# A change to a kernel

A Trainium2 kernel in Tile. Each change is traced through the code before it is run; then its result is given, and at the end why.

## The inputs

From the reference program:

~~~python
D_MODEL = 1024
BATCH = 1
SEQ = 1024
DEPTH = 2
HEAD_DIM = 64
ROT_DIM = HEAD_DIM // 4
ROPE_THETA = 500000.0
A_HEADS = (D_MODEL // 2) // (2 * HEAD_DIM)
B_HEADS = (D_MODEL // 2) // HEAD_DIM
KV_LORA = D_MODEL // 4
IDX_HEADS = 4
IDX_DIM = 64
TOPK_MAX = 256
QBLOCK = 128
C_WIDTH = D_MODEL // 2
CONV_W = 3
POOL_WINDOWS = (2, 4, 8, 16)
POOL_WIDTH = D_MODEL // 2
POOL_GROUP = POOL_WIDTH // len(POOL_WINDOWS)
MEM_LEN = 256
X_HEADS = 4
X_HEAD_DIM = D_MODEL // 8
D_FF = 4 * D_MODEL
EPS = 1e-6
N_EVEN = (DEPTH + 1) // 2
N_ODD = DEPTH // 2
EVEN_SPLITS = (A_HEADS * 2 * HEAD_DIM, A_HEADS * 2 * HEAD_DIM, A_HEADS * 2 * HEAD_DIM,
               B_HEADS * HEAD_DIM, KV_LORA, IDX_HEADS * IDX_DIM, IDX_DIM, IDX_HEADS)
EVEN_IN = sum(EVEN_SPLITS)
ODD_SPLITS = (C_WIDTH, C_WIDTH, C_WIDTH, POOL_WIDTH)
ODD_IN = sum(ODD_SPLITS)
kernel_name = 'hybrid_diff_dsa_conv_pool_trunk'
~~~

The reference program's inputs, by name, type and shape:

~~~text
x: float32 [1, 1024, 1024]
mem: float32 [1, 256, 1024]
positions: int32 [1, 1024]
g_mix: float32 [2, 1024]
g_xattn: float32 [2, 1024]
g_mem: float32 [2, 1024]
g_mlp: float32 [2, 1024]
wq_x: float32 [2, 1024, 512]
wkv_x: float32 [2, 1024, 1024]
gq_x: float32 [2, 128]
gk_x: float32 [2, 128]
wo_x: float32 [2, 512, 1024]
w_up: float32 [2, 1024, 4096]
w_down: float32 [2, 4096, 1024]
w_in_e: float32 [1, 1024, 2628]
gq_a: float32 [1, 64]
gk_a: float32 [1, 64]
lam_q1: float32 [1, 64]
lam_k1: float32 [1, 64]
lam_q2: float32 [1, 64]
lam_k2: float32 [1, 64]
g_sub_a: float32 [1, 128]
g_kv_b: float32 [1, 256]
w_kv_up_b: float32 [1, 256, 1024]
gq_b: float32 [1, 64]
gk_b: float32 [1, 64]
g_kidx: float32 [1, 64]
w_out_e: float32 [1, 1024, 1024]
w_in_o: float32 [1, 1024, 2048]
conv_w: float32 [1, 3, 512]
w_pool: float32 [1, 4, 128, 128]
pool_scale: float32 [1, 512]
w_out_o: float32 [1, 1024, 1024]
~~~

## The kernel

This version passes the check below. Parts that the changes do not touch are left out, as marked.

~~~python
from contextlib import ExitStack
import numpy as np
import concourse.bass as bass
import concourse.tile as tile
from concourse import mybir
from concourse.masks import make_identity
F32 = mybir.dt.float32
F32R = mybir.dt.float32r
BF = mybir.dt.bfloat16
I32 = mybir.dt.int32
AF = mybir.ActivationFunctionType
ALU = mybir.AluOpType
AX = mybir.AxisListType
PSUM = bass.MemoryType.PSUM
DRAM = bass.MemoryType.DRAM
P = 128
D = 1024
S = 1024
NC = D // P
NT = S // P
HW_ = 512
EPS = 1e-6
TOPK = 256
NEG = -1e30
BIG = 3.0e38
LAM_INIT = 0.8 - 0.6 * float(np.exp(-0.3 * 0))
INV = [float(v) for v in (np.float32(500000.0) ** (-np.arange(0, 16, 2, dtype=np.float32) / np.float32(16.0))).astype(np.float32)]
EXT = [max(256, (t + 1) * P) for t in range(NT)]
EOFF = [sum(EXT[:t]) for t in range(NT + 1)]
SOFF = [sum(EXT[2:t]) for t in range(2, NT + 1)]
def drain(gen):
    for _ in gen:
        pass
def weave(side, filler, each=None):
    owed = 0.0
    for want in side:
        owed += want if each is None else each
        while owed > 0:
            v = next(filler, None)
            if v is None:
                break
            owed -= v
def body(tc, x, mem, positions, g_mix, g_xattn, g_mem, g_mlp, wq_x, wkv_x, gq_x, gk_x,
         wo_x, w_up, w_down, w_in_e, gq_a, gk_a, lam_q1, lam_k1, lam_q2, lam_k2,
         g_sub_a, g_kv_b, w_kv_up_b, gq_b, gk_b, g_kidx, w_out_e, w_in_o, conv_w,
         w_pool, pool_scale, w_out_o, out, dbg=None):
    nc = tc.nc
    act = nc.scalar.activation
    V = nc.vector
    G = nc.gpsimd
    dbg = dbg or {}
    def tap(name, ap):
        if name in dbg:
            nc.gpsimd.dma_start(dbg[name], ap)
    top = ExitStack()
    def pool(name, space=None, st=top, bufs=1, **kw):
        if space is not None:
            kw["space"] = space
        return st.enter_context(tc.tile_pool(name=name, bufs=bufs, **kw))
    cp = pool("const")
    dr = pool("dram", DRAM)
    auxp = pool("aux")
    def aux(name, dt=F32):
        return auxp.tile([P, 1040], dt, name=name, tag="aux", bufs=8)
    nc.scalar.preload_act_table_set("natural_log_exp_and_others")
    ident = cp.tile([P, P], F32, name="ident")
    make_identity(nc, ident)
    ones_d = cp.tile([P, P], F32, name="ones_d")
    G.memset(ones_d, 1.0 / D)
    ones_h = cp.tile([P, P], F32, name="ones_h")
    G.memset(ones_h, 1.0 / P)
    epst = cp.tile([P, 1], F32, name="epst")
    G.memset(epst, EPS)
    grow = cp.tile([P, P], F32, name="grow")
    G.memset(grow, 0.0)
    gat = {}
    row = 0
    for nm, ap in (("g_mix", g_mix), ("g_xattn", g_xattn), ("g_mem", g_mem), ("g_mlp", g_mlp),
                   ("conv_w", conv_w.rearrange("o i c -> (o i) c")), ("pool_scale", pool_scale),
                   ("gq_x", gq_x), ("gk_x", gk_x), ("g_kv_b", g_kv_b), ("g_sub_a", g_sub_a)):
# ... lines 81 to 85 left out
    gcol = cp.tile([P, P], F32, name="gcol")
    def gc(nm, i):
        j = gat[nm] + i
        return gcol[:, j:j + 1]
    def split(src, H, L, scale=None, E=None):
        if scale is None:
            act(H, src, AF.Copy)
            (E or V).tensor_sub(L, src, H.bitcast(F32))
        else:
            act(H, src, AF.Copy, scale=scale)
            V.scalar_tensor_tensor(L, src, scale, H.bitcast(F32), op0=ALU.mult, op1=ALU.subtract)
    def zero(o, like):
        V.tensor_scalar(o, like, BIG, 0.0, op0=ALU.is_gt, op1=ALU.mult)
    def mm3(ps, a, b, first, last):
        (aH, aL), (bH, bL) = a, b
        nc.tensor.matmul(ps, aH, bH, start=first, stop=False)
        nc.tensor.matmul(ps, aH, bL, start=False, stop=False)
        nc.tensor.matmul(ps, aL, bH, start=False, stop=last)
    def newton(o, v, y, t, eps):
        V.scalar_tensor_tensor(t, v, eps, y, op0=ALU.add, op1=ALU.mult)
        V.scalar_tensor_tensor(t, t, -0.5, y, op0=ALU.mult, op1=ALU.mult)
        V.scalar_tensor_tensor(o, t, 1.5, y, op0=ALU.add, op1=ALU.mult)
    def rsqrt(o, ms, y, t, scale=1.0):
        if scale != 1.0:
            V.tensor_scalar(ms, ms, scale, None, op0=ALU.mult)
        act(y, ms, AF.Ln, bias=epst)
        act(y, y, AF.Exp, scale=-0.5)
        newton(o, ms, y, t, EPS)
    xTd = dr.tile([NC, P, S], F32, name="xTd")
    qkvd = dr.tile([S, 8, 3, P], F32, name="qkvd")
    mkvd = dr.tile([2, 2, P, 1024], F32, name="mkvd")
    def mk_w(st, n):
        wp = pool("wp", st=st)
        def wunit(src, a, b, name, E=None):
            raw = wp.tile([P, 1024], F32, name=name + "r", tag="wr", bufs=2)
            nc.sync.dma_start(raw[:, :a * b].rearrange("p (a b) -> p a b", a=a), src)
            H = wp.tile([P, 1024], F32R, name=name + "h", tag="wh", bufs=n)
            L = wp.tile([P, 1024], F32R, name=name + "l", tag="wl", bufs=n)
            split(raw[:, :a * b], H[:, :a * b], L[:, :a * b], E=E)
            return (H[:, :a * b].rearrange("p (a b) -> p a b", a=a),
                    L[:, :a * b].rearrange("p (a b) -> p a b", a=a))
        return wunit
    def kcols(w, c0, n):
        return w.rearrange("(c p) n -> p c n", p=P)[:, :, c0:c0 + n]
    att = ExitStack()
    ap_ = pool("att", st=att)
    bias = ap_.tile([P, EOFF[NT]], BF, name="bias")
    fq = ap_.tile([P, NT, 16], F32, name="fq")
    nfq = ap_.tile([P, NT, 16], F32, name="nfq")
    fk = ap_.tile([P, NT, 16], F32, name="fk")
    lam = ap_.tile([P, 1], F32, name="lam")
    tri = ap_.tile([P, 256], BF, name="tri")
    identb = ap_.tile([P, P], BF, name="identb")
    V.tensor_copy(identb, ident)
    G.memset(tri, 0.0)
    G.affine_select(tri[:, :P], tri[:, :P], pattern=[[-1, P]], compare_op=ALU.is_ge, fill=NEG, base=0,
# ... lines 142 to 149 left out
    psp = pool("ps1", PSUM, st=p1)
    wunit = mk_w(p1, 4)
    def mm(name):
        return psp.tile([P, 512], F32, name=name, tag="mm", bufs=8)
    def op(name):
        return opp.tile([P, HW_], F32R, name=name, tag="op", bufs=32)
    def tmp(name, dt=F32):
        return lp.tile([P, 512], dt, name=name, tag="tmp", bufs=4)
    def sm(name, shape):
        return lp.tile(shape, F32, name=name, tag=name)
    xs = []
    for t in range(NT):
        xt = aux(f"x{t}")
        nc.sync.dma_start(xt[:, :D], x[0, t * P:(t + 1) * P, :])
        xs.append(xt)
        if t == 3:
            widx = [wunit(kcols(w_in_e[0], 2304, 324)[:, k0:k1, :], k1 - k0, 324, "wi", V)
                    for k0, k1 in ((0, 3), (3, 6), (6, 8))]
    pg = mm("pg")
    nc.tensor.transpose(pg[:, :P], grow, ident)
    V.tensor_copy(gcol, pg[:, :P])
# ... lines 171 to 176 left out
    def prep_x(hf):
        for c in range(NC):
            ps = mm("xtp")
            for i in range(4):
                nc.tensor.transpose(ps[:, i * P:(i + 1) * P], xs[4 * hf + i][:, c * P:(c + 1) * P], ident)
            H, L = op("xgH"), op("xgL")
            split(ps, H, L, gc("g_mix", c))
            xg[hf][c] = (H, L)
            xc = tmp("xc")
            if c % 2:
                V.tensor_copy(xc, ps)
            else:
                act(xc, ps, AF.Copy)
            nc.sync.dma_start(xTd[c, :, hf * HW_:(hf + 1) * HW_], xc)
            yield 0.5
    def stat_x(hf):
        for t in range(4 * hf, 4 * hf + 4):
            jk = lp.tile([P, 1024], BF, name="junk", tag="junk", bufs=1)
            act(jk, xs[t][:, :D], AF.Square, accum_out=ssq[:, t:t + 1])
        sl = slice(4 * hf, 4 * hf + 4)
        rsqrt(r[:, sl], ssq[:, sl], ry[:, sl], rt[:, sl], 1.0 / D)
        V.tensor_scalar(r16[:, sl], r[:, sl], 1.0 / 16.0, None, op0=ALU.mult)
    drain(prep_x(0))
    stat_x(0)
    cosT = lp.tile([P, NT, 8], F32, name="cosT")
    sinT = lp.tile([P, NT, 8], F32, name="sinT")
    posi = lp.tile([P, NT], I32, name="posi")
# ... lines 204 to 206 left out
    ang = lp.tile([P, NT, 8], F32, name="ang", tag="qky", bufs=4)
    for i in range(8):
        V.tensor_scalar(ang[:, :, i], posf, INV[i], None, op0=ALU.mult)
    nn = lp.tile([P, NT, 8], F32, name="nn", tag="qky", bufs=4)
    rr = lp.tile([P, NT, 8], F32, name="rr", tag="qky", bufs=4)
# ... lines 212 to 215 left out
    MAGIC = 12582912.0
    V.tensor_scalar(nn, ang, float(1 / (2 * np.pi)), None, op0=ALU.mult)
    V.tensor_scalar(nn, nn, MAGIC, None, op0=ALU.add)
    V.tensor_scalar(nn, nn, MAGIC, None, op0=ALU.subtract)
    for cc, src in ((c1, ang), (c2, rr), (c3, rr), (c4, rr)):
        V.scalar_tensor_tensor(rr, nn, -cc, src, op0=ALU.mult, op1=ALU.add)
    V.tensor_scalar(rr, rr, 0.5, None, op0=ALU.mult)
    r2 = lp.tile([P, NT, 8], F32, name="r2", tag="qky", bufs=4)
    V.tensor_mul(r2, rr, rr)
    def horner(o, cs):
        V.tensor_scalar(o, r2, cs[-1], cs[-2], op0=ALU.mult, op1=ALU.add)
        for cc in cs[-3::-1]:
            V.tensor_mul(o, o, r2)
            V.tensor_scalar(o, o, cc, None, op0=ALU.add)
    fac = [1.0]
    for i in range(1, 16):
        fac.append(fac[-1] * i)
    horner(nn, [(-1.0) ** i / fac[2 * i + 1] for i in range(7)])
    V.tensor_mul(nn, nn, rr)
    horner(rr, [(-1.0) ** i / fac[2 * i] for i in range(8)])
    V.scalar_tensor_tensor(sinT, nn, 2.0, rr, op0=ALU.mult, op1=ALU.mult)
    V.scalar_tensor_tensor(cosT, nn, -2.0, nn, op0=ALU.mult, op1=ALU.mult)
    V.tensor_scalar(cosT, cosT, 1.0, None, op0=ALU.add)
    def grow_bc(ap, n, nm, **kw):
        t_ = lp.tile([P, n], F32, name=nm, **kw)
        nc.scalar.dma_start(t_, ap.to_broadcast([P, n]))
        return t_
    gqa = grow_bc(gq_a, 64, "gqa")
    gka = grow_bc(gk_a, 64, "gka")
    gqb = grow_bc(gq_b, 64, "gqb")
    gkb = grow_bc(gk_b, 64, "gkb")
# ... lines 247 to 258 left out
    V.tensor_scalar(lam, lam, LAM_INIT, None, op0=ALU.add)
    def rope(E, v, t0, nt, nh, tag):
# ... lines 261 to 267 left out
        else:
            ts_ = [lp.tile([P, n], F32, name=f"rp{i}", tag=f"rp{i}", bufs=2) for i in range(4)]
# ... lines 270 to 276 left out
    idxs = lp.tile([P, NT, 324], F32, name="idxs")
    def idx_proj(ts_):
        for t in ts_:
            ps = mm("pidx")
            hf, i = divmod(t, 4)
            sl = slice(i * P, (i + 1) * P)
            for c in range(NC):
                H, L = xg[hf][c]
                wH, wL = widx[c // 3]
                mm3(ps[:, :324], (H[:, sl], L[:, sl]), (wH[:, c % 3, :], wL[:, c % 3, :]), c == 0, c == NC - 1)
            act(idxs[:, t, :320], ps[:, :320], AF.Copy, scale=r[:, t:t + 1])
            act(idxs[:, t, 320:324], ps[:, 320:324], AF.Copy, scale=r16[:, t:t + 1])
            yield 3.3
# ... lines 290 to 297 left out
    def idx_fin(hf):
        sl = slice(4 * hf, 4 * hf + 4)
        kiv = idxs[:, sl, 256:320]
        ksq = tmp("ksq")[:, :256].rearrange("p (a b) -> p a b", a=4)
        act(ksq, kiv, AF.Square)
        V.tensor_reduce(ki_ms[:, sl], ksq, axis=AX.X, op=ALU.add)
        rsqrt(kf[:, sl], ki_ms[:, sl], ry[:, sl], rt[:, sl], 1.0 / 64)
        V.tensor_mul(kiv, kiv, kf[:, sl, None].to_broadcast([P, 4, 64]))
        V.tensor_mul(kiv, kiv, gki[:, None, :].to_broadcast([P, 4, 64]))
        rope(V, idxs[:, sl, :320].rearrange("p t (h e) -> p t h e", e=64), 4 * hf, 4, 5, "i")
        act(kis[:, sl, :64], kiv, AF.Copy)
        V.tensor_sub(kis[:, sl, 64:], kiv, kis[:, sl, :64].bitcast(F32))
    def kit(hf):
        ps = mm("kitp")
        for i in range(4):
            nc.tensor.transpose(ps[:, i * P:(i + 1) * P], kis[:, 4 * hf + i, :].bitcast(F32), ident)
        V.tensor_copy(kiT[:, hf * 512:(hf + 1) * 512], ps)
# ... lines 315 to 323 left out
    isc = lp.tile([P, SOFF[-1]], F32, name="isc")
    def iview(t):
        return isc[:, SOFF[t - 2]:SOFF[t - 2] + EXT[t]]
    NS = NT - 2
# ... lines 328 to 331 left out
    bits = lp.tile([P, NS], I32, name="bits")
    cand = lp.tile([P, NS], I32, name="cand")
    keep = lp.tile([P, NS], I32, name="keep")
# ... lines 335 to 339 left out
    def jnk():
        return lp.tile([P, 1024], BF, name="junk", tag="junk", bufs=1)
    DV = [i for i in range(NS) if i % 2]
    AC = [i for i in range(NS) if i % 2 == 0]
    COL = {i: k for k, i in enumerate(DV + AC)}
    ND = len(DV)
    jact = lp.tile([P, 896], BF, name="jact")
    kact = sm("kact", [P, NS])
    def topk():
        qTs = {}
        def q_prep(t):
            qs = lp.tile([P, 4, 192], F32R, name="qis", tag="qis", bufs=2)
            qv = idxs[:, t, :256].rearrange("p (h e) -> p h e", h=4)
            act(qs[:, :, 0:64], qv, AF.Copy)
            V.tensor_sub(qs[:, :, 64:128], qv, qs[:, :, 0:64].bitcast(F32))
            act(qs[:, :, 128:192], qv, AF.Copy)
            qTs[t] = (qs, aux("qiT", F32R))
        def q_tr(t):
            qs, qT = qTs[t]
            for j in range(2):
                ps = mm("qitp")
                for h in range(4):
                    nc.tensor.transpose(ps[:, h * P:(h + 1) * P], qs[:, h, 64 * j:64 * j + 128].bitcast(F32), ident)
                if j:
                    V.tensor_copy(qT[:, j * 512:(j + 1) * 512], ps)
                else:
                    act(qT[:, j * 512:(j + 1) * 512], ps, AF.Copy)
        q_prep(2)
        q_prep(3)
        yield 1.
        kit(1)
        q_tr(2)
        yield 1.
        for t in range(2, NT):
            i = t - 2
            qs, qT = qTs[t]
            ext = EXT[t]
            for k0 in range(0, ext, 512):
                kn = min(512, ext - k0)
                m0 = min(k0, ext - 256) if kn < 256 else k0
                mn = max(kn, 256)
                dst = iview(t)[:, k0:k0 + kn]
                for h in range(4):
                    ps = mm("isc")
                    for j in range(2):
                        nc.tensor.matmul(ps[:, :mn], qT[:, j * 512 + h * P:j * 512 + (h + 1) * P],
# ... lines 386 to 389 left out
                    if h == 0:
                        V.tensor_scalar(dst, rl[:, :kn], wi, None, op0=ALU.mult)
                    else:
                        V.scalar_tensor_tensor(dst, rl[:, :kn], wi, dst, op0=ALU.mult, op1=ALU.add)
                    if h == 1 and k0 == 0:
                        if t + 1 < NT:
                            q_tr(t + 1)
                        if t + 2 < NT:
                            q_prep(t + 2)
                    yield 0.6
            dg = iview(t)[:, t * P:(t + 1) * P]
            G.affine_select(dg, dg, pattern=[[-1, P]], compare_op=ALU.is_ge, fill=-BIG / 3, base=0,
                            channel_multiplier=1)
        tap("isc", isc)
        yield 1.
        for i in range(NS):
            c = COL[i]
# ... lines 407 to 409 left out
            G.memset(kact[:, c:c + 1], float(EXT[i + 2] + 1))
            yield 1.
        V.tensor_scalar(sgn, cnt, float(TOPK), None, op0=ALU.is_lt)
        V.tensor_mul(krow, sgn, kext)
        V.tensor_scalar(krow, krow, float(TOPK), None, op0=ALU.add)
        V.tensor_scalar(sgn, sgn, -2.0, 1.0, op0=ALU.mult, op1=ALU.add)
        V.scalar_tensor_tensor(kact, krow, -2.0, kact, op0=ALU.mult, op1=ALU.add)
        for i in range(NS):
            c = COL[i]
            E = G if i % 2 else V
            E.tensor_scalar(iview(i + 2), iview(i + 2), sgn[:, c:c + 1], 1.0, op0=ALU.mult, op1=ALU.mult)
            yield 0.6
        for b in range(30, -1, -1):
            V.tensor_scalar(cand, bits, 1 << b, None, op0=ALU.bitwise_or)
# ... lines 424 to 428 left out
            for i in DV:
                c = COL[i]
                V.tensor_scalar(jnk()[:, :EXT[i + 2]], iview(i + 2), cf_[:, c:c + 1], None,
                                op0=ALU.is_ge, op1=ALU.add, accum_out=cnt[:, c:c + 1])
            yield 4.2
            V.tensor_tensor(keep[:, :ND], cnt[:, :ND], krow[:, :ND], op=ALU.is_ge)
            V.tensor_tensor(keep[:, ND:], cnt[:, ND:], kact[:, ND:], op=ALU.is_le)
            V.copy_predicated(bits, keep, cand)
        thr = bits.bitcast(F32)
        for i in AC:
            c = COL[i]
            t = i + 2
            ext = EXT[t]
            far = aux("far")[:, :ext]
            V.tensor_scalar(far, iview(t), thr[:, c:c + 1], BIG, op0=ALU.is_lt, op1=ALU.mult)
            V.tensor_tensor_reduce(far, far, iview(t), op0=ALU.add, op1=ALU.min, scale=1.0, scalar=BIG,
                                   accum_out=xthr[:, c:c + 1])
            yield 1.5
        V.tensor_copy(xthr[:, :ND], thr[:, :ND])
        V.tensor_mul(xthr, xthr, sgn)
        for i in range(NS):
# ... lines 450 to 453 left out
            E = G if i % 2 else V
            E.tensor_scalar(v, v, sgn[:, c:c + 1], 1.0, op0=ALU.mult, op1=ALU.mult)
            yield 0.6
        for i in range(NS):
            t = i + 2
            c = COL[i]
            ext = EXT[t]
            v = iview(t)
            th = xthr[:, c:c + 1]
            gt = aux("gt")[:, :ext]
            eq = aux("eq")[:, :ext]
            cu = aux("cu")[:, :ext]
            V.tensor_scalar(gt, v, th, None, op0=ALU.is_gt, op1=ALU.add, accum_out=cnt[:, c:c + 1])
            V.tensor_scalar(eq, v, th, None, op0=ALU.is_equal)
            V.tensor_tensor_scan(cu, eq, eq, 0.0, op0=ALU.add, op1=ALU.bypass)
            yield 1.5
            V.tensor_scalar(need[:, c:c + 1], cnt[:, c:c + 1], -1.0, float(TOPK), op0=ALU.mult, op1=ALU.add)
            V.scalar_tensor_tensor(eq, cu, need[:, c:c + 1], eq, op0=ALU.is_le, op1=ALU.mult)
            V.scalar_tensor_tensor(gt, gt, -1.0, eq, op0=ALU.add, op1=ALU.add)
            yield 1.5
            act(bias[:, EOFF[t]:EOFF[t] + ext], gt, AF.Copy, scale=-NEG)
            yield 0.5
        tap("bias", bias)
    def w_in(c0, name):
        return lambda: [wunit(kcols(w_in_e[0], c0, 256)[:, 4 * i:4 * i + 4, :], 4, 256, name, G) for i in range(2)]
    def proj(w, name, evac):
        for t in range(NT):
            hf, i = divmod(t, 4)
            sl = slice(i * P, (i + 1) * P)
            ps = mm(name)[:, :256]
            for c in range(NC):
                H, L = xg[hf][c]
                wH, wL = w[c // 4]
                mm3(ps, (H[:, sl], L[:, sl]), (wH[:, c % 4, :], wL[:, c % 4, :]), c == 0, c == NC - 1)
            evac(ps, t)
            yield 2.6
    my = sm("my", [P, NT, 4])
    mt = sm("mt", [P, NT, 4])
    mf = sm("mf", [P, NT, 4])
    def qk_block(mmf, g, j, tabs, h0, scl):
        def run(w):
            ms = lp.tile([P, NT, 4], F32, name="msq", tag="msq", bufs=2)
            def evac(ps, t):
                pv = ps.rearrange("p (h e) -> p h e", h=4)
                sq = lp.tile([P, 4, 64], F32, name="sq", tag="sq", bufs=2)
                if scl:
                    act(sq, pv, AF.Square, scale=r[:, t:t + 1])
                else:
                    act(sq, pv, AF.Square)
                y = lp.tile([P, 4, 64], F32, name="qky", tag="qky", bufs=4)
                V.tensor_mul(y, pv, g[:, None, :].to_broadcast([P, 4, 64]))
                V.tensor_reduce(ms[:, t, :], sq, axis=AX.X, op=ALU.add)
                rope(G, y[:, None, :, :], t, 1, 4, "q")
                nc.sync.dma_start(qkvd[t * P:(t + 1) * P, h0 // 2:h0 // 2 + 2, j, :],
                                    y.rearrange("p (a b) e -> p a (b e)", a=2))
            yield from mmf(w, evac)
            rsqrt(mf, ms, my, mt, 1.0 / 64)
            for tab, k in tabs:
                if scl:
                    V.scalar_tensor_tensor(tab[:, :, h0:h0 + 4], mf, k, r[:, :, None].to_broadcast([P, NT, 4]),
                                           op0=ALU.mult, op1=ALU.mult)
                else:
                    V.tensor_scalar(tab[:, :, h0:h0 + 4], mf, k, None, op0=ALU.mult)
        return run
    def v_block(mmf, u0, scl):
        def run(w):
            def evac(ps, t):
                y = lp.tile([P, 256], F32, name="vy", tag="qky", bufs=4)
                if scl:
                    act(y, ps, AF.Copy, scale=r[:, t:t + 1])
                else:
                    act(y, ps, AF.Copy)
                nc.sync.dma_start(qkvd[t * P:(t + 1) * P, u0:u0 + 2, 2, :],
                                    y.rearrange("p (a b) -> p a b", a=2))
            yield from mmf(w, evac)
        return run
    cms = sm("cms", [P, NT])
    cf = sm("cf", [P, NT])
    cy = sm("cy", [P, NT])
    ct = sm("ct", [P, NT])
    ckT = []
    def ck_block(w):
        ckT.extend([(aux(f"ckH{i}", F32R), aux(f"ckL{i}", F32R)) for i in range(2)])
        todo = []
        def ck_tr():
            t, ck = todo.pop(0)
            ps2 = mm("cktp")
            for j in range(2):
                nc.tensor.transpose(ps2[:, j * P:(j + 1) * P], ck[:, j * P:(j + 1) * P], ident)
            for j in range(2):
                split(ps2[:, j * P:(j + 1) * P], ckT[j][0][:, t * P:(t + 1) * P],
                      ckT[j][1][:, t * P:(t + 1) * P], gc("g_kv_b", j))
        def evac(ps, t):
            ck = lp.tile([P, 256], F32, name="ck", tag="ck", bufs=2)
            act(ck, ps, AF.Copy, scale=r[:, t:t + 1])
            jk = lp.tile([P, 256], F32, name="ckj", tag="sq", bufs=2)
            act(jk, ck, AF.Square, accum_out=cms[:, t:t + 1])
            sl = slice(t, t + 1)
            rsqrt(cf[:, sl], cms[:, sl], cy[:, sl], ct[:, sl], 1.0 / 256)
            V.tensor_scalar(ck, ck, cf[:, sl], None, op0=ALU.mult)
            todo.append((t, ck))
            if t:
                ck_tr()
        yield from proj(w, "pck", evac)
        ck_tr()
    def w_kv(c0, name):
        return lambda: wunit(w_kv_up_b[0].rearrange("(c p) n -> p c n", p=P)[:, :, c0:c0 + 256], 2, 256, name, G)
    def kvproj(w, evac):
        for t in range(NT):
            sl = slice(t * P, (t + 1) * P)
            ps = mm("pkv")[:, :256]
            for j in range(2):
                mm3(ps, (ckT[j][0][:, sl], ckT[j][1][:, sl]), (w[0][:, j, :], w[1][:, j, :]), j == 0, j == 1)
            evac(ps, t)
            yield 0.65
    mnat = []
    def mem_load():
        for i in range(2):
            mt_ = aux(f"mem{i}")
            nc.sync.dma_start(mt_[:, :D], mem[0, i * P:(i + 1) * P, :])
            act(jnk(), mt_[:, :D], AF.Square, accum_out=cms[:, i:i + 1])
            mnat.append(mt_)
        rsqrt(cf[:, 0:2], cms[:, 0:2], cy[:, 0:2], ct[:, 0:2], 1.0 / D)
        for i in range(2):
            V.tensor_scalar(mnat[i][:, :D], mnat[i][:, :D], cf[:, i:i + 1], None, op0=ALU.mult)
    mos = [[], []]
    def mem_tr(l):
        mo = mos[l]
        for c in range(0, NC, 2):
            ps = mm("memtp")
            for d_ in range(2):
                for i in range(2):
                    nc.tensor.transpose(ps[:, (2 * d_ + i) * P:(2 * d_ + i + 1) * P],
                                        mnat[i][:, (c + d_) * P:(c + d_ + 1) * P], ident)
            H, L = op("mH"), op("mL")
            for d_ in range(2):
                s_ = slice(256 * d_, 256 * d_ + 256)
                split(ps[:, s_], H[:, s_], L[:, s_], gc("g_mem", l * NC + c + d_))
                mo.append((H[:, s_], L[:, s_]))
    def w_mk(l, h):
        return lambda: wunit(kcols(wkv_x[l], h * P, P), NC, P, "wk", G)
    def w_mv(l, n):
        return lambda: [wunit(kcols(wkv_x[l], 512 + n * 256, 256)[:, 4 * i:4 * i + 4, :], 4, 256, "wv", G)
                        for i in range(2)]
    mtail = []
    def mk_block(l, h):
        def run(w):
            if h == 0 and l == 0:
                mem_load()
                mem_tr(0)
            mo = mos[l]
            ps = mm("mk")[:, :256]
            for c in range(NC):
                mm3(ps, (w[0][:, c, :], w[1][:, c, :]), mo[c], c == 0, c == NC - 1)
            kk = lp.tile([P, 256], F32, name="mkk", tag="qky", bufs=4)
            sq = lp.tile([P, 256], F32, name="mks", tag="qky", bufs=4)
            act(kk, ps, AF.Copy)
            act(sq, ps, AF.Square)
            def tail():
                pm = mm("mkm")[:, :256]
                nc.tensor.matmul(pm, ones_h, sq, start=True, stop=True)
                y = tmp("mky")[:, :256]
                t2 = tmp("mkt")[:, :256]
                rsqrt(sq, pm, y, t2)
                V.scalar_tensor_tensor(kk, kk, gc("gk_x", l), sq, op0=ALU.mult, op1=ALU.mult)
                nc.sync.dma_start(mkvd[l, 0, :, h * 256:(h + 1) * 256], kk)
            while mtail:
                mtail.pop(0)()
            mtail.append(tail)
            yield 2.6
        return run
    def mv_block(l, n):
        def run(w):
            while mtail:
                mtail.pop(0)()
            if n == 1 and l == 0:
                mem_tr(1)
            mo = mos[l]
            for i in range(2):
                ps = mm("mv")[:, :256]
                for c in range(NC):
                    H, L = mo[c]
                    sl = slice(i * P, (i + 1) * P)
                    mm3(ps, (H[:, sl], L[:, sl]), (w[c // 4][0][:, c % 4, :], w[c // 4][1][:, c % 4, :]),
                        c == 0, c == NC - 1)
                vv = tmp("mvv")[:, :256]
                act(vv, ps, AF.Copy)
                nc.sync.dma_start(mkvd[l, 1, :, i * 512 + n * 256:i * 512 + (n + 1) * 256], vv)
                yield 2.6
        return run
    QT = [(fq, 0.125), (nfq, -0.125)]
    KT = [(fk, 1.0)]
    def pj(name):
        return lambda w, ev: proj(w, name, ev)
    blocks = []
    for u in range(2):
        blocks += [(w_in(u * 256, "qa"), qk_block(pj("pqa"), gqa, 0, QT, 4 * u, True)),
                   (w_in(512 + u * 256, "ka"), qk_block(pj("pka"), gka, 1, KT, 4 * u, True)),
                   (w_in(1024 + u * 256, "va"), v_block(pj("pva"), 2 * u, True))]
    blocks += [(w_in(2048, "ck"), ck_block)]
    for u in range(2):
        blocks += [(w_in(1536 + u * 256, "qb"), qk_block(pj("pqb"), gqb, 0, QT, 8 + 4 * u, True))]
    for u in range(2):
        blocks += [(w_kv(u * 256, "kb"), qk_block(kvproj, gkb, 1, KT, 8 + 4 * u, False)),
                   (w_kv(512 + u * 256, "vb"), v_block(kvproj, 4 + 2 * u, False))]
    for l in range(2):
        blocks += [(w_mk(l, h), mk_block(l, h)) for h in range(4)]
        blocks += [(w_mv(l, n), mv_block(l, n)) for n in range(2)]
    def all_blocks():
        w = blocks[0][0]()
        for n, (_, run) in enumerate(blocks):
            nw = blocks[n + 1][0]() if n + 1 < len(blocks) else None
            yield from run(w)
            w = nw
    ab = all_blocks()
    weave(topk(), ab)
    drain(ab)
    while mtail:
        mtail.pop(0)()
    tap("fq", fq)
    tap("fk", fk)
    p1.close()
    p2 = ExitStack()
    up = pool("p2", st=p2, reuse_waits="tile")
    psp2 = pool("ps2", PSUM, st=p2)
    def pm2(name):
        return psp2.tile([P, 512], F32, name=name, tag="mm", bufs=4)
    units = {}
    mix = []
    toks = []
    pairs_ = iter([(u, pr) for u in range(8) for pr in range(4)])
    def load():
        u, pr = next(pairs_, (None, None))
        if u is not None:
            tk = up.tile([P, 2, 3, P], F32, name="tok", tag="tok", bufs=3)
            nc.sync.dma_start(tk.rearrange("p t j e -> p t (j e)"),
                              qkvd[pr * 256:(pr + 1) * 256, u].rearrange("(t p) j e -> p t (j e)", p=P))
            toks.append(tk)
    load()
    load()
    def prep(u):
        isA = u < 4
        U = units[u] = dict(q={})
        U["k"] = [up.tile([P, S], F32R, name="kT", tag="kT", bufs=4) for _ in range(2)]
        vw = [P, NT, P] if isA else [P, NT, 4, 64]
        U["v"] = tuple(up.tile(vw, F32R, name=nm, tag=nm, bufs=2) for nm in ("vH", "vL"))
        for pr in range(4):
            tk = toks.pop(0)
            load()
            qv = tk[:, :, 0, :].rearrange("p t (h e) -> p t h e", h=2)
            kv = tk[:, :, 1, :].rearrange("p t (h e) -> p t h e", h=2)
            ks = up.tile([P, 2, 2, P], F32R, name="ks", tag="ks", bufs=2)
            G.tensor_mul(kv, kv, fk[:, 2 * pr:2 * pr + 2, 2 * u:2 * u + 2][:, :, :, None].to_broadcast([P, 2, 2, 64]))
            act(ks[:, :, :, 0:64], kv, AF.Copy)
            G.tensor_sub(ks[:, :, :, 64:128], kv, ks[:, :, :, 0:64].bitcast(F32))
            qs = up.tile([P, 2, 2, 192], F32R, name="qs", tag="qs", bufs=2)
            act(qs[:, :, :, 0:64], qv, AF.Copy)
# ... lines 711 to 713 left out
            vH, vL = U["v"]
            ts_ = slice(2 * pr, 2 * pr + 2)
            if isA:
                act(vH[:, ts_, :], vv, AF.Copy)
                V.tensor_sub(vL[:, ts_, :], vv, vH[:, ts_, :].bitcast(F32))
            else:
                v4 = vv.rearrange("p t (h e) -> p t h e", h=2)
                for q_ in (vH, vL):
                    zero(q_[:, ts_, 1:3, :], v4)
                act(vH[:, ts_, 0:4:3, :], v4, AF.Copy)
                V.tensor_sub(vL[:, ts_, 0:4:3, :], v4, vH[:, ts_, 0:4:3, :].bitcast(F32))
            yield
            ps = pm2("ktp")
            for c in range(2):
# ... lines 728 to 731 left out
            for i in range(2):
# ... lines 733 to 738 left out
                qT = up.tile([P, 4, P], F32R, name="qT", tag="qT", bufs=10)
                U["q"][t] = qT
                if i:
                    V.tensor_copy(qT.rearrange("p a b -> p (a b)"), ps)
                else:
                    act(qT.rearrange("p a b -> p (a b)"), ps, AF.Copy)
            yield
    steps = [(u, t) for u in range(8) for t in range(NT)]
    st_ = {}
    def scores(i, c):
# ... lines 749 to 751 left out
        if c == 0:
            st_[i] = dict(p=[], mx=up.tile([P, 2], F32, name="mx", tag="mx", bufs=4),
                          nb=up.tile([P, 2], F32, name="nb", tag="nb", bufs=4),
                          su=up.tile([P, 2], F32, name="su", tag="su", bufs=4), src=[])
        T = st_[i]
        ps = psp2.tile([P, 1024], F32, name="lg", tag="lg", bufs=2)
        qT, kT = units[u]["q"][t], units[u]["k"][c]
        for k0 in range(0, ext, 512):
# ... lines 760 to 764 left out
            if masked:
                w = 256 if t == 0 else P
                nc.tensor.matmul(ps[:, ext - w:ext], identb, tri[:, :w], start=False, stop=True)
        pt = up.tile([P, 1024], F32, name="p", tag="p", bufs=6)
        mx = T["mx"][:, c:c + 1]
        if isA:
            V.tensor_reduce(mx, ps[:, :ext], axis=AX.X, op=ALU.max)
            T["src"].append(ps)
        else:
            V.tensor_tensor_reduce(pt[:, :ext], ps[:, :ext], bias[:, EOFF[t]:EOFF[t] + ext], op0=ALU.add, op1=ALU.max,
                                   scale=1.0, scalar=-3e38, accum_out=mx)
            T["src"].append(pt)
        T["p"].append(pt)
        hd = 2 * u + c
        V.tensor_mul(T["nb"][:, c:c + 1], mx, nfq[:, t, hd:hd + 1])
    def exps(i, c):
        u, t = steps[i]
        T, ext, hd = st_[i], EXT[t], 2 * u + c
        act(T["p"][c][:, :ext], T["src"][c][:, :ext], AF.Exp, bias=T["nb"][:, c:c + 1], scale=fq[:, t, hd:hd + 1],
            accum_out=T["su"][:, c:c + 1])
    def norms(i):
        u, t = steps[i]
        T, ext = st_[i], EXT[t]
        ri = T["su"]
        V.reciprocal(ri, ri)
        p0, p1_ = T["p"]
        if u < 4:
            G.tensor_scalar(p0[:, :ext], p0[:, :ext], ri[:, 0:1], 1.0, op0=ALU.mult, op1=ALU.mult)
            V.tensor_scalar(ri[:, 1:2], ri[:, 1:2], lam, -1.0, op0=ALU.mult, op1=ALU.mult)
        else:
            for c, p_ in enumerate(T["p"]):
                G.tensor_scalar(p_[:, :ext], p_[:, :ext], ri[:, c:c + 1], 1.0, op0=ALU.mult, op1=ALU.mult)
    def combine(i):
        u, t = steps[i]
        T, ext = st_[i], EXT[t]
        if u < 4:
            p0, p1_ = T["p"]
            V.scalar_tensor_tensor(p0[:, :ext], p1_[:, :ext], T["su"][:, 1:2], p0[:, :ext],
                                   op0=ALU.mult, op1=ALU.add)
    PT = {}
    def groups(i):
        u, t = steps[i]
        return [(h, k0) for h in range(1 if u < 4 else 2) for k0 in range(0, t + 1, 4)]
    def transp(i, h, k0):
# ... lines 809 to 812 left out
        if key not in PT:
            PT[key] = tuple(up.tile([P, 4, 256], F32R, name=nm, tag="PT", bufs=12) for nm in ("PH", "PL"))
# ... lines 815 to 818 left out
        ps = pm2("ptp")
# ... lines 820 to 824 left out
    def values(i):
# ... lines 826 to 842 left out
        if isA:
            scr = up.tile([P, 3, 256], F32, name="scr", tag="tok", bufs=3)
            sq, y, t2 = scr[:, 0, :], scr[:, 1, :], scr[:, 2, :]
            G.tensor_mul(sq, dst, dst)
            def fin():
                pn = pm2("an")[:, :256]
                nc.tensor.matmul(pn, ones_h, sq, start=True, stop=True)
                rsqrt(sq, pn, y, t2)
                V.tensor_scalar(sq, sq, 1.0 - LAM_INIT, None, op0=ALU.mult)
                V.scalar_tensor_tensor(dst, dst, gc("g_sub_a", 0), sq, op0=ALU.mult, op1=ALU.mult)
# ... lines 853 to 856 left out
    NSTEP = len(steps)
# ... lines 858 to 895 left out
    wunit = mk_w(top, 4)
    def mm(name):
        return psp3.tile([P, 512], F32, name=name, tag="mm", bufs=8)
    def op(name):
        return opp3.tile([P, HW_], F32R, name=name, tag="op", bufs=32)
    def tmp(name, dt=F32):
        return lp3.tile([P, 512], dt, name=name, tag="tmp", bufs=5)
    hs = [slice(0, HW_), slice(HW_, S)]
    xT = []
    for c in range(NC):
        t_ = xp.tile([P, S], F32, name=f"xT{c}")
        nc.sync.dma_start(t_, xTd[c])
        xT.append(t_)
    class Stage:
        def __init__(self, gain, row):
            self.gain, self.row = gain, row
            self.xg = [[None] * NC for _ in range(2)]
            self.rb = [None, None]
            self.acc = [None, None]
        def chunk(self, hf, c):
            src = xT[c][:, hs[hf]]
            H, L = op("xgH"), op("xgL")
            split(src, H, L, gc(self.gain, self.row * NC + c))
            self.xg[hf][c] = (H, L)
            if c == 0:
                self.acc[hf] = lp3.tile([P, HW_], F32, name="acc", tag="acc", bufs=2)
# ... lines 922 to 926 left out
            if c == NC - 1:
                ps = mm("ms")
                nc.tensor.matmul(ps, ones_d, self.acc[hf], start=True, stop=True)
                rb = lp3.tile([P, HW_], F32, name="rb", tag="rb", bufs=2)
# ... lines 931 to 933 left out
    def out_proj(wsrc, opnd, K, nxt, ncol):
        per = ncol // P
        ws = {}
        def wl(n):
            g = n // per
            if g not in ws:
                kk = 1024 // ncol
                ws[g] = [wunit(kcols(wsrc, g * ncol, ncol)[:, i * kk:(i + 1) * kk, :], min(K, kk), ncol, "wo")
                         for i in range((K + kk - 1) // kk)]
            kk = 1024 // ncol
            return lambda k: tuple(z[:, k % kk, (n % per) * P:(n % per + 1) * P] for z in ws[g][k // kk])
# ... lines 945 to 954 left out
    for hf in range(2):
        for c in range(NC):
            H, L = op("mxH"), op("mxL")
# ... lines 958 to 963 left out
    def cross(l, s, nxt):
# ... lines 965 to 968 left out
        kH = xp_.tile([P, 1024], F32R, name="mkH", tag="mkH")
        kL = xp_.tile([P, 1024], F32R, name="mkL", tag="mkL")
# ... lines 971 to 973 left out
        vH = xp_.tile([P, 1024], F32R, name="mvH", tag="mvH")
        vL = xp_.tile([P, 1024], F32R, name="mvL", tag="mvL")
# ... lines 976 to 979 left out
        for hf in range(2):
            qn = []
            for h in range(4):
# ... lines 983 to 994 left out
                HL = aux("qHL", F32R)
                split(q, HL[:, :512], HL[:, 512:1024])
                qn.append(HL)
            PT = [[(op("PH"), op("PL")) for _ in range(2)] for _ in range(4)] if False else None
            PT = [[None, None] for _ in range(4)]
# ... lines 1000 to 1002 left out
            for t in range(4):
                pr = aux("xp")
                mx = lp3.tile([P, 4], F32, name="xmx", tag="xmx", bufs=2)
                su = lp3.tile([P, 4], F32, name="xsu", tag="xsu", bufs=2)
# ... lines 1007 to 1031 left out
            for h in range(4):
# ... lines 1033 to 1036 left out
                H, L = op("oH"), op("oL")
# ... lines 1038 to 1040 left out
        out_proj(wo_x[l], o, 4, nxt, 256)
    def pairs(ngroup, first, second, add, nxt):
        pend = first(0)
        for g in range(ngroup):
# ... lines 1045 to 1056 left out
    def mlp(l, s, nxt):
        def first(g):
            w = [wunit(kcols(w_up[l], g * 256 + i * P, P), NC, P, "wu") for i in range(2)]
            ops = [[None, None], [None, None]]
            for hf in range(2):
                for i in range(2):
# ... lines 1063 to 1068 left out
                    HL = aux("uHL", F32R)
# ... lines 1070 to 1082 left out
    rec = cp.tile([P, 16], F32, name="rec")
    G.iota(rec, pattern=[[1, 16]], base=1, channel_multiplier=0, allow_small_or_imprecise_dtypes=True)
    V.reciprocal(rec, rec)
    odd = ExitStack()
    oddp = pool("odd", st=odd)
    pads = [oddp.tile([P, 1040], F32, name=f"pad{i}") for i in range(3)]
    def lin_chunk(c0, name, evac):
        w = wunit(kcols(w_in_o[0], c0, P), NC, P, name)
        for hf in range(2):
            ps = mm(name)
            for c in range(NC):
                mm3(ps, (w[0][:, c, :], w[1][:, c, :]), s3.xg[hf][c], c == 0, c == NC - 1)
            evac(hf, ps)
    def conv_chunk(j):
        u = pads[j % 3]
        def e1(hf, ps):
            if hf == 0:
                zero(u[:, 0:16], ps[:, 0:16])
            V.tensor_mul(u[:, 16 + hf * 512:528 + hf * 512], ps, s3.rb[hf])
        def e2(hf, ps):
            sl = u[:, 16 + hf * 512:528 + hf * 512]
            h_ = tmp("hc")
            V.tensor_mul(h_, ps, s3.rb[hf])
            G.tensor_mul(sl, sl, h_)
        lin_chunk(512 + j * P, "gc", e1)
        lin_chunk(1024 + j * P, "hc", e2)
        res = [None, None]
        def e3(hf, ps):
            b = 16 + hf * 512
            g_ = tmp("gb")
            V.tensor_mul(g_, ps, s3.rb[hf])
            cv = tmp("cv")
            act(cv, u[:, b:b + 512], AF.Copy, scale=gc("conv_w", 8 + j))
            V.scalar_tensor_tensor(cv, u[:, b - 1:b + 511], gc("conv_w", 4 + j), cv, op0=ALU.mult, op1=ALU.add)
            V.scalar_tensor_tensor(cv, u[:, b - 2:b + 510], gc("conv_w", j), cv, op0=ALU.mult, op1=ALU.add)
            G.tensor_mul(cv, cv, g_)
            HL = aux("cHL", F32R)
            split(cv, HL[:, :512], HL[:, 512:1024])
            res[hf] = (HL[:, :512], HL[:, 512:1024])
        lin_chunk(j * P, "gb", e3)
        return res
    def pool_chunk(g):
        z = pads[0]
        def e(hf, ps):
            if hf == 0:
                zero(z[:, 0:16], ps[:, 0:16])
            V.tensor_mul(z[:, 16 + hf * 512:528 + hf * 512], ps, s3.rb[hf])
# ... lines 1130 to 1138 left out
        hd = lp3.tile([P, 16], F32, name="phd", tag="phd")
# ... lines 1140 to 1142 left out
        V.tensor_sub(cur[:, 16:1040], cur[:, 16:1040], z[:, 16:1040])
        wpl = wunit(w_pool[0, g].rearrange("p (a n) -> p a n", a=1), 1, P, "wpl")
        res = []
        for hf in range(2):
            HL = aux("pHL", F32R)
            split(cur[:, 16 + hf * 512:528 + hf * 512], HL[:, :512], HL[:, 512:1024])
            ps = mm("pool")
            mm3(ps, (wpl[0][:, 0, :], wpl[1][:, 0, :]), (HL[:, :512], HL[:, 512:1024]), True, True)
            HL2 = aux("dHL", F32R)
            split(ps, HL2[:, :512], HL2[:, 512:1024], gc("pool_scale", g))
            res.append((HL2[:, :512], HL2[:, 512:1024]))
        return res
    def odd_first(g):
        r_ = []
        for i in range(2):
            j = (2 * g + i) % 4
            r_.append(conv_chunk(j) if g < 2 else pool_chunk(j))
        ops = [[r_[0][hf], r_[1][hf]] for hf in range(2)]
        return ops, [w_out_o[0, (2 * g + i) * P:(2 * g + i + 1) * P, :].rearrange("p (a n) -> p a n", a=1)
                     for i in range(2)]
# ... lines 1163 to 1171 left out
    def finish(hf, c):
        ps = mm("fin")
        for i in range(4):
            nc.tensor.transpose(ps[:, i * P:(i + 1) * P], xT[c][:, hf * 512 + i * P:hf * 512 + (i + 1) * P], ident)
        o_ = tmp("fo")
        act(o_, ps, AF.Copy)
        nc.sync.dma_start(out[0, hf * 512:(hf + 1) * 512, c * P:(c + 1) * P].rearrange("(t p) d -> p t d", p=P),
                          o_.rearrange("p (t d) -> p t d", t=4))
    mlp(1, s5, finish)
    top.close()
_INS = ['x', 'mem', 'positions', 'g_mix', 'g_xattn', 'g_mem', 'g_mlp', 'wq_x', 'wkv_x', 'gq_x', 'gk_x',
        'wo_x', 'w_up', 'w_down', 'w_in_e', 'gq_a', 'gk_a', 'lam_q1', 'lam_k1', 'lam_q2', 'lam_k2',
        'g_sub_a', 'g_kv_b', 'w_kv_up_b', 'gq_b', 'gk_b', 'g_kidx', 'w_out_e', 'w_in_o', 'conv_w',
        'w_pool', 'pool_scale', 'w_out_o']
def kernel(**inputs):
    import concourse.bacc as _bacc
    from concourse.bass_utils import run_bass_kernel_spmd as _run
    nc = _bacc.Bacc("TRN2", target_bir_lowering=False, num_devices=1)
    arrays, args = {}, []
    for name in _INS:
        a = np.ascontiguousarray(inputs[name])
        arrays[f"in_{name}_dram"] = a
        args.append(nc.dram_tensor(f"in_{name}_dram", a.shape, mybir.dt.from_np(a.dtype), kind="ExternalInput").ap())
    args.append(nc.dram_tensor("out_0_dram", (1, S, D), F32, kind="ExternalOutput").ap())
    with tile.TileContext(nc) as tc:
        body(tc, *args)
    r = _run(nc, [arrays], core_ids=[0])
    return r.results[0]["out_0_dram"]
~~~

## The check

Each version is built for the chip and then run in the instruction-level simulator with its race detector on. The run must end, and the outputs must be finite and agree with the reference within bounds. A version can fail by a data race, a semaphore race, a deadlock, NaN or inf, wrong values, a read of memory that it has not written, or a refusal by the build. The simulator fills memory that was never written with NaN and refuses most reads of bytes that still belong to an earlier tile. Tile gives a tile its slot at its first write; tiles of one tag take their slots in the order in which the code first writes them, while other ready work may be reordered; a deadlock over slots is found when the kernel is built.

## Change 1, to the kernel above

~~~diff
--- before.py
+++ after.py
@@ -116,11 +116,13 @@
     mkvd = dr.tile([2, 2, P, 1024], F32, name="mkvd")
     def mk_w(st, n):
         wp = pool("wp", st=st)
-        def wunit(src, a, b, name, E=None):
+        def wunit(src, a, b, name, E=None, HL=None):
             raw = wp.tile([P, 1024], F32, name=name + "r", tag="wr", bufs=2)
             nc.sync.dma_start(raw[:, :a * b].rearrange("p (a b) -> p a b", a=a), src)
-            H = wp.tile([P, 1024], F32R, name=name + "h", tag="wh", bufs=n)
-            L = wp.tile([P, 1024], F32R, name=name + "l", tag="wl", bufs=n)
+            if HL is None:
+                HL = (wp.tile([P, 1024], F32R, name=name + "h", tag="wh", bufs=n),
+                      wp.tile([P, 1024], F32R, name=name + "l", tag="wl", bufs=n))
+            H, L = HL
             split(raw[:, :a * b], H[:, :a * b], L[:, :a * b], E=E)
             return (H[:, :a * b].rearrange("p (a b) -> p a b", a=a),
                     L[:, :a * b].rearrange("p (a b) -> p a b", a=a))
@@ -475,7 +477,7 @@
             yield 0.5
         tap("bias", bias)
     def w_in(c0, name):
-        return lambda: [wunit(kcols(w_in_e[0], c0, 256)[:, 4 * i:4 * i + 4, :], 4, 256, name, G) for i in range(2)]
+        return lambda E: [wunit(kcols(w_in_e[0], c0, 256)[:, 4 * i:4 * i + 4, :], 4, 256, name, E) for i in range(2)]
     def proj(w, name, evac):
         for t in range(NT):
             hf, i = divmod(t, 4)
@@ -556,16 +558,23 @@
                 ck_tr()
         yield from proj(w, "pck", evac)
         ck_tr()
-    def w_kv(c0, name):
-        return lambda: wunit(w_kv_up_b[0].rearrange("(c p) n -> p c n", p=P)[:, :, c0:c0 + 256], 2, 256, name, G)
-    def kvproj(w, evac):
-        for t in range(NT):
-            sl = slice(t * P, (t + 1) * P)
-            ps = mm("pkv")[:, :256]
-            for j in range(2):
-                mm3(ps, (ckT[j][0][:, sl], ckT[j][1][:, sl]), (w[0][:, j, :], w[1][:, j, :]), j == 0, j == 1)
-            evac(ps, t)
-            yield 0.65
+    kvw = []
+    def kv_load():
+        for j in range(2):
+            H, L = aux("kvH", F32R), aux("kvL", F32R)
+            wunit(w_kv_up_b[0, j * P:(j + 1) * P, :].rearrange("p (a n) -> p a n", a=1), 1, D, "kv", V, (H, L))
+            kvw.append((H, L))
+    def kvproj(c0):
+        def f(_, evac):
+            for t in range(NT):
+                sl = slice(t * P, (t + 1) * P)
+                ps = mm("pkv")[:, :256]
+                for j in range(2):
+                    mm3(ps, (ckT[j][0][:, sl], ckT[j][1][:, sl]), tuple(z[:, c0:c0 + 256] for z in kvw[j]),
+                        j == 0, j == 1)
+                evac(ps, t)
+                yield 0.65
+        return f
     mnat = []
     def mem_load():
         for i in range(2):
@@ -579,22 +588,24 @@
     mos = [[], []]
     def mem_tr(l):
         mo = mos[l]
+        big = [(aux("mH", F32R), aux("mL", F32R)) for _ in range(2)]
         for c in range(0, NC, 2):
             ps = mm("memtp")
             for d_ in range(2):
                 for i in range(2):
                     nc.tensor.transpose(ps[:, (2 * d_ + i) * P:(2 * d_ + i + 1) * P],
                                         mnat[i][:, (c + d_) * P:(c + d_ + 1) * P], ident)
-            H, L = op("mH"), op("mL")
+            H, L = big[c // 4]
             for d_ in range(2):
                 s_ = slice(256 * d_, 256 * d_ + 256)
-                split(ps[:, s_], H[:, s_], L[:, s_], gc("g_mem", l * NC + c + d_))
-                mo.append((H[:, s_], L[:, s_]))
+                o_ = slice(256 * ((c + d_) % 4), 256 * ((c + d_) % 4) + 256)
+                split(ps[:, s_], H[:, o_], L[:, o_], gc("g_mem", l * NC + c + d_))
+                mo.append((H[:, o_], L[:, o_]))
     def w_mk(l, h):
-        return lambda: wunit(kcols(wkv_x[l], h * P, P), NC, P, "wk", G)
+        return lambda E: wunit(kcols(wkv_x[l], h * P, P), NC, P, "wk", E)
     def w_mv(l, n):
-        return lambda: [wunit(kcols(wkv_x[l], 512 + n * 256, 256)[:, 4 * i:4 * i + 4, :], 4, 256, "wv", G)
-                        for i in range(2)]
+        return lambda E: [wunit(kcols(wkv_x[l], 512 + n * 256, 256)[:, 4 * i:4 * i + 4, :], 4, 256, "wv", E)
+                          for i in range(2)]
     mtail = []
     def mk_block(l, h):
         def run(w):
@@ -645,29 +656,39 @@
     KT = [(fk, 1.0)]
     def pj(name):
         return lambda w, ev: proj(w, name, ev)
-    blocks = []
+    qa = [(w_in(u * 256, "qa"), qk_block(pj("pqa"), gqa, 0, QT, 4 * u, True)) for u in range(2)]
+    ka = [(w_in(512 + u * 256, "ka"), qk_block(pj("pka"), gka, 1, KT, 4 * u, True)) for u in range(2)]
+    va = [(w_in(1024 + u * 256, "va"), v_block(pj("pva"), 2 * u, True)) for u in range(2)]
+    qb = [(w_in(1536 + u * 256, "qb"), qk_block(pj("pqb"), gqb, 0, QT, 8 + 4 * u, True)) for u in range(2)]
+    ck = [(w_in(2048, "ck"), ck_block)]
+    kvs = []
     for u in range(2):
-        blocks += [(w_in(u * 256, "qa"), qk_block(pj("pqa"), gqa, 0, QT, 4 * u, True)),
-                   (w_in(512 + u * 256, "ka"), qk_block(pj("pka"), gka, 1, KT, 4 * u, True)),
-                   (w_in(1024 + u * 256, "va"), v_block(pj("pva"), 2 * u, True))]
-    blocks += [(w_in(2048, "ck"), ck_block)]
-    for u in range(2):
-        blocks += [(w_in(1536 + u * 256, "qb"), qk_block(pj("pqb"), gqb, 0, QT, 8 + 4 * u, True))]
-    for u in range(2):
-        blocks += [(w_kv(u * 256, "kb"), qk_block(kvproj, gkb, 1, KT, 8 + 4 * u, False)),
-                   (w_kv(512 + u * 256, "vb"), v_block(kvproj, 4 + 2 * u, False))]
+        kvs += [qk_block(kvproj(u * 256), gkb, 1, KT, 8 + 4 * u, False),
+                v_block(kvproj(512 + u * 256), 4 + 2 * u, False)]
+    mems = []
     for l in range(2):
-        blocks += [(w_mk(l, h), mk_block(l, h)) for h in range(4)]
-        blocks += [(w_mv(l, n), mv_block(l, n)) for n in range(2)]
+        mems += [(w_mk(l, h), mk_block(l, h)) for h in range(4)]
+        mems += [(w_mv(l, n), mv_block(l, n)) for n in range(2)]
+    early = va + mems + ck + qa
+    late = ka + qb
     def all_blocks():
-        w = blocks[0][0]()
+        blocks = early + late
+        w = blocks[0][0](G)
         for n, (_, run) in enumerate(blocks):
-            nw = blocks[n + 1][0]() if n + 1 < len(blocks) else None
+            nw = blocks[n + 1][0](G if n + 1 < len(early) else V) if n + 1 < len(blocks) else None
             yield from run(w)
+            if n == len(early) - 1:
+                yield None
             w = nw
+    def all_kv():
+        for run in kvs:
+            yield from run(None)
     ab = all_blocks()
-    weave(topk(), ab)
-    drain(ab)
+    first = iter(lambda: next(ab), None)
+    weave(topk(), first)
+    drain(first)
+    kv_load()
+    weave((0.65 for _ in ab), all_kv())
     while mtail:
         mtail.pop(0)()
     tap("fq", fq)
@@ -1193,7 +1214,7 @@
         arrays[f"in_{name}_dram"] = a
         args.append(nc.dram_tensor(f"in_{name}_dram", a.shape, mybir.dt.from_np(a.dtype), kind="ExternalInput").ap())
     args.append(nc.dram_tensor("out_0_dram", (1, S, D), F32, kind="ExternalOutput").ap())
-    with tile.TileContext(nc) as tc:
+    with tile.TileContext(nc, schedule_with_timeline_sim=True) as tc:
         body(tc, *args)
     r = _run(nc, [arrays], core_ids=[0])
     return r.results[0]["out_0_dram"]
~~~

### Trace

1. The diff by hunk.
 - `wunit` gains `HL=None`; a caller may supply its own H and L tiles in place of tags `wh`/`wl`.
 - `w_in`, `w_mk`, `w_mv` become `lambda E:`, so the split engine (G or V) is chosen per call.
 - `w_kv` goes. `kv_load` puts both 128-row halves of `w_kv_up_b` into four `aux` tiles, and `kvproj(c0)` slices them.
 - `mem_tr` writes four `aux` tiles instead of eight `op` tiles.
 - Blocks are split into `early`, `late` and `kvs`, with a `yield None` between the first two; `late` is woven with `all_kv()`.
 - `TileContext` gets `schedule_with_timeline_sim=True`.

2. `wunit` with given tiles. `raw[:, :1024]` is viewed as `p 1 1024`. The source `w_kv_up_b[0, j*P:(j+1)*P, :]` is 128 x 1024 (8 heads x 128) with a=1, so the shapes match. `aux` tiles are 1040 wide and F32R, and `[:, :1024]` fits. The split runs `act(H, src, AF.Copy)`, then `V.tensor_sub(L, src, H.bitcast(F32))`, all in SBUF. In the G form, operands are SBUF too, so the rule that GpSimd has no PSUM port is not touched. Legal.

3. KV slices. `c0` is 0, 512, 256, 768 in `kvs` order; the last slice ends at 1024. The old view `(c p) n` took row c*128+p, and the new j takes the same rows. Matmul shapes: stationary 128x128, moving 128x256, output 256 fp32 in one bank. `kvw` is filled by `kv_load()` before the weave pulls `all_kv`. `kvproj` takes `(_, evac)`, and `mmf(w, evac)` passes two arguments with w None. Nothing reads that None.

4. Memory operand layout. c=0: `big[0]`, o_ = 0:256 and 256:512. c=2: `big[0]`, 512:768 and 768:1024. c=4: `big[1]`, 0:512. c=6: `big[1]`, 512:1024. `mo` has eight entries in order c. Reads in mk take `mo[c]` whole, and in mv `sl` inside 256. Every column read has been written.

5. Does the sentinel iterator lose or duplicate work? `iter(lambda: next(ab), None)` stops when `next(ab)` returns None. Every other yield is a number. `yield None` follows `yield from run(w)` for n = len(early)-1, so the tail of qa u=1 (rsqrt and tables) has run. After that stop the iterator is exhausted and does not call `ab` again, so weave's `next(filler, None)` breaks cleanly. The ka weights are already split (with V) and bound by `w = nw` on resume.

6. Where does each block fall inside `topk`? Side cost: 2 at the start, 10 chunks x 4 heads x 0.6 = 24, then 1, 6, 3.6, giving 36.6 before the bit loop. The bit loop adds 31 x 4.2 = 130.2, to 166.8. Filler: va 41.6, mems 2 x 20.8, ck 20.8, qa 41.6; in all 145.6. The memory blocks start at 41.6, inside the bit loop, after all six `qiT` tiles have had their last reader traced. All of early ends inside the bit loop.

7. Does the `aux` tag with 8 slots lock? At `mem_load`: 2 (mem0, mem1). `mem_tr(0)`: 6. `mem_tr(1)` is called in `mv_block(0, 1)` before that block's own reads of `mos[0]`, so ten tiles are named. First writes: c=0 writes `big[0]` H and L, making 8. c=4 first writes `big[1]` H, which needs a release.
 - mem0 and mem1 are last read by the transposes of c=6. Those transposes write only an `mm` tile, of which there are 8. The c=4 tile is held by the blocked split, and c=6 takes another; at least six places serve this and what precedes it. The c=6 transposes need no aux slot, so they are ready and can go ahead.
 - Then mem0 and mem1 are free and `big[1]` H and L take their slots: 4 + 4 = 8 exactly.
 - The matmuls of mv(0,1) on `mos[0]` depend on no new aux tile either, so a second way out exists. The suspected cycle is not there.

8. Next aux users. ckT (4) is first written after mv(0,1) in code order, so `mos[0]` is released by readers that precede it; big1's 4 plus 4 is 8. The readers of big1, mk/mv(1,*), are also before ck in code. Then `far`: ckT 4 + 1. Then gt, eq, cu: 4 + 3 = 7, with a slot to spare. The next i's gt takes the eighth; its eq waits for the previous tiles, whose readers are earlier. `kv_load` needs 4: after `act(bias...)` only ckT remains, total 8. No aux tile is allocated until `kvproj` ends.

9. Other rings in the memory move. `op` has 32 slots and `xg` fills all 32 (2 x 8 x 2) until the last proj. Since `mem_tr` no longer uses `op`, running it early is not blocked by `xg`. `junk` (bufs 1) is written by `mem_load` and by the DV loop; each tile has one writer and no later reader, so it frees at once. `cms/cf/cy/ct` are now used by memory first and ck afterwards; both write before they read. `mnat` stays live until `mem_tr(1)`, which step 7 counted.

10. Weight ring `wh`/`wl` of 4: current pair plus next pair is 4. `wr` of 2 holds only raw. During the pause at `yield None` two ka pairs remain; `kv_load` uses only `wr`, whose earlier readers, the ka splits, precede it.

11. Does the last weave leave KV work undone, since no drain follows it? Side yields: ka 16 + qb 16 = 32. KV yields: 4 x 8 = 32. Each side step adds 0.65 and one filler value subtracts exactly 0.65, so owed returns to 0.0 and each step pulls one. Step 1: ka0 t=0, kb0 t=0. Step 9: the tail of ka0, then ka1 t=0; the pull runs the tail of kb0 and vb0 t=0. Step 32: qb1 t=7, then vb1 t=7, whose evac precedes its yield. `v_block` has no tail after its last yield. kb1's tail ran at step 25. The 33rd request to `ab` runs qb1's tail. All work is emitted.

12. Shared scratch under the interleave. `msq` has 2 slots: at step 9 ka0's is read in its tail, then ka1's is written while kb0's is live, giving 2; likewise at 25. `my`, `mt`, `mf` are shared, but each rsqrt and its table writes stand without a yield between them, and Tile orders the reuse. `qky` 4 and `sq` 2 live only within one evac. `fk` columns 0..7 come from ka and 8..15 from kb; `fq` from qa and qb; all 16 are complete before phase 2. qkvd slots (u, j) are all written once.

13. Names. `first`, `ck`, `ka`, `va` are new body-level names; `ck_block` inner functions bind their own `ck`, and `mm3`, `pairs`, `mlp` bind their own `first`. `mtail` is emptied by mv(1,0). The removed `blocks` has no other printed reader.

14. The scheduler flag alters the order of ready work, not the dependencies. The Trainium skill does not say what it does. Hidden lines of `topk`, `rope` and `values` are unchanged.

15. Weighing. The riskiest new access is the first write of `big[1]` in `mem_tr(1)` with all 8 aux slots held; it is closed by the c=6 transposes, which read mem0/mem1 last and need only an `mm` bank. The equality of 32 and 32 yields is exact. No fault was found; the forecast is a pass, with residual risk in slot scheduling under the new flag.

Verdict before the run: it passes the check (chance of passing: 85 in 100).

### Result

The version passed the check.

## Why change 1 passed

A near version deadlocked:

~~~text
DeadlockException: Deadlock detected!
Tile qbh_4472 (needed by I-4474, InstActivation from kernel.py::92) is waiting for a slot of tag 'wh' of pool 'wp' (bufs=4); all of that tag's slots are held by kah_3381, kah_3387, kah_3939, kah_3945.
Tile qbr_4905 (needed by I-4906, InstDMACopy from kernel.py::121) is waiting for a slot of tag 'wr' of pool 'wp' (bufs=2); all of that tag's slots are held by qbr_4470, qbr_4476.
Tile kvL_3933 (needed by I-3936, InstTensorTensor from kernel.py::93) is waiting for a slot of tag 'aux' of pool 'aux' (bufs=8); all of that tag's slots are held by ckH0_2552, ckH1_2554, ckL0_2553, ckL1_2555, kvH_3926, kvH_3932, kvL_3927, kvr_3931.
[cut]
~~~

From that version to this one:

~~~diff
--- before.py
+++ after.py
@@ -117,9 +117,11 @@
     def mk_w(st, n):
         wp = pool("wp", st=st)
-        def wunit(src, a, b, name, E=None):
+        def wunit(src, a, b, name, E=None, HL=None):
             raw = wp.tile([P, 1024], F32, name=name + "r", tag="wr", bufs=2)
             nc.sync.dma_start(raw[:, :a * b].rearrange("p (a b) -> p a b", a=a), src)
-            H = wp.tile([P, 1024], F32R, name=name + "h", tag="wh", bufs=n)
-            L = wp.tile([P, 1024], F32R, name=name + "l", tag="wl", bufs=n)
+            if HL is None:
+                HL = (wp.tile([P, 1024], F32R, name=name + "h", tag="wh", bufs=n),
+                      wp.tile([P, 1024], F32R, name=name + "l", tag="wl", bufs=n))
+            H, L = HL
             split(raw[:, :a * b], H[:, :a * b], L[:, :a * b], E=E)
             return (H[:, :a * b].rearrange("p (a b) -> p a b", a=a),
@@ -560,7 +562,6 @@
     def kv_load():
         for j in range(2):
-            wr, H, L = aux("kvr"), aux("kvH", F32R), aux("kvL", F32R)
-            nc.sync.dma_start(wr[:, :D], w_kv_up_b[0, j * P:(j + 1) * P, :])
-            split(wr[:, :D], H[:, :D], L[:, :D])
+            H, L = aux("kvH", F32R), aux("kvL", F32R)
+            wunit(w_kv_up_b[0, j * P:(j + 1) * P, :].rearrange("p (a n) -> p a n", a=1), 1, D, "kv", V, (H, L))
             kvw.append((H, L))
     def kvproj(c0):
@@ -1214,5 +1215,5 @@
         args.append(nc.dram_tensor(f"in_{name}_dram", a.shape, mybir.dt.from_np(a.dtype), kind="ExternalInput").ap())
     args.append(nc.dram_tensor("out_0_dram", (1, S, D), F32, kind="ExternalOutput").ap())
-    with tile.TileContext(nc) as tc:
+    with tile.TileContext(nc, schedule_with_timeline_sim=True) as tc:
         body(tc, *args)
     r = _run(nc, [arrays], core_ids=[0])
~~~

Code fact: tag `aux` has `bufs=8`. At `kv_load()` the four `ckH`/`ckL` tiles must stay, because `kvproj` still reads them, and the two `kvH` and two `kvL` tiles must live as long. That is 4 + 4 = 8, with no room for a ninth. The line that keeps it right is `wunit(..., 1, D, "kv", V, (H, L))`: the raw weights go to `tag="wr"`, and only H and L come from `aux`.

The near version also took `aux("kvr")` for each half. The message shows the second half: four ck tiles, `kvH_3926` and `kvL_3927` of the first half, then `kvr_3931` and `kvH_3932`, which makes 8. `kvL_3933` needs a ninth slot for I-3936, the `InstTensorTensor`, which is the `tensor_sub` of `split`. That subtraction is the last reader of `kvr_3931`, so the slot it waits for is freed only by itself. The other slots belong to tiles that the later `kvproj` matmuls read, and those matmuls need the missing L. The `wh` and `wr` waits in the message are likely consequences. The scheduler flag differs too, but it adds no slot; neither version with only the flag changed was run (not run). The pass settles nothing about the chip.

The trace in hindsight. The forecast was right. Step 8 decided it: after the threshold work "only ckT remains, total 8". With step 2 (the caller supplies H and L) and step 10 (raw tiles in `wr`), it covers the near version's fault. Step 15 ranked `mem_tr(1)` as riskiest; its count also holds (2 + 4 + 2 = 8 before `big[1]`), but the run that broke did so in `kv_load`. Recounted: side cost 36.6 before the bit loop, early filler 145.6, and 32 yields against 32. The result settles the doubts about the `aux` ring and the interleave for this build. Step 14 on the scheduler flag was a guess about the builder, and it left hidden lines of `topk` and `rope` unjudged.

To carry over. When a change moves long-lived tiles into a shared tag, count the tiles live at each first write, scratch included: a scratch tile whose last reader also makes the first write of the tile without a slot can never free it.
